# A change to a kernel

A Trainium2 kernel in raw Bass. Each change is traced through the code before it is run; then its result is given, and at the end why.

## The inputs

From the reference program:

~~~python
D_MODEL = 1024
BATCH = 1
SEQ = 256
DEPTH = 2
GRID_W = 64
CTX_LEN = 256
N_MIXERS = 2
NORM_EPS = 1e-6
DN_QK_HEADS = 8
DN_V_HEADS = 16
DN_HEAD_K = 128
DN_HEAD_V = 128
DN_KEY_DIM = DN_QK_HEADS * DN_HEAD_K
DN_VAL_DIM = DN_V_HEADS * DN_HEAD_V
DN_CONV_DIM = 2 * DN_KEY_DIM + DN_VAL_DIM
DN_CONV_K = 5
DN_CHUNK = 64
DN_IN_DIM = DN_CONV_DIM + DN_VAL_DIM + 4 * DN_V_HEADS
DT_MIN = 0.001
DT_MAX = 0.1
ATT_Q_HEADS = 8
ATT_KV_HEADS = 2
ATT_HEAD_DIM = 128
ATT_Q_DIM = ATT_Q_HEADS * ATT_HEAD_DIM
ATT_KV_DIM = ATT_KV_HEADS * ATT_HEAD_DIM
ATT_IN_DIM = ATT_Q_DIM + 2 * ATT_KV_DIM + ATT_Q_DIM
ATT_BLOCK = 128
ROPE_THETA = 10000.0
N_DN_LAYERS = (DEPTH + N_MIXERS - 1) // N_MIXERS
N_ATT_LAYERS = DEPTH // N_MIXERS
F32 = jnp.float32
DEPTH_2 = 1
SSM_INNER = D_MODEL
SSM_HEAD_DIM = 64
SSM_HEADS = SSM_INNER // SSM_HEAD_DIM
SSM_GROUPS = 2
SSM_STATE = 128
SSM_CONV = 5
SSM_CHUNK = 128
SSM_CONV_DIM = SSM_INNER + 2 * SSM_GROUPS * SSM_STATE
RWKV_DIM = D_MODEL // 2
def setup_inputs(seed=0):
    out = dict(first_inputs(seed))
    for name, value in second_inputs(seed + 1).items():
        if name != "x":
            out[name + "_2"] = value
    return out
def setup_inputs(seed=0):
    import zlib
    import numpy as np
    out = dict(_drawn_inputs(seed))
    spreads = {}
    factors = {'norm_g': 6.199,
     'dn_o_norm_g': 8.0,
     'att_q_norm_g': 8.0,
     'att_k_norm_g': 8.0,
     'ssm_conv_b_2': 3.872,
     'ssm_d_2': 25.423,
     'rwkv_w_up_2': 3.593,
     'rwkv_a0_2': 3.328,
     'rwkv_a_up_2': 5.298,
     'rwkv_k_k_2': 101.581,
     'rwkv_k_a_2': 2.794,
     'rwkv_ln_w_2': 4.522,
     'rwkv_ln_b_2': 22.853,
     'hgrn_norm_w_2': 3.966,
     'ssm_norm_w_2': 4.314,
     'norm2_w_2': 2.899}
    for name, (base, spread) in spreads.items():
        noise = np.random.default_rng([zlib.crc32(name.encode()), seed]).standard_normal(out[name].shape)
        drawn = base * np.exp(spread * noise) if base else spread * noise
        out[name] = __import__('jax').numpy.asarray(drawn.astype(out[name].dtype))
    for name, factor in factors.items():
        out[name] = (out[name] * factor).astype(out[name].dtype)
    return out
~~~

## The kernel

This version passes the check below. Parts that the changes do not touch are left out, as marked.

~~~python
import math
from contextlib import ExitStack, contextmanager
import numpy as np
import concourse.bass as bass
from concourse import mybir
F32 = mybir.dt.float32
ALU = mybir.AluOpType
ACT = mybir.ActivationFunctionType
AX = mybir.AxisListType
P = 128
D = 1024
KT = D // P
CTX = 256
SEQ = 256
TOK = CTX + SEQ
TT = TOK // P
CHUNK = 1024
SLOTS = 6
EPS = 1e-6
LEVELS = 7
QK_HEADS = 8
V_HEADS = 16
DN_GROUP = 6
ATT_Q = 8
ATT_KV = 2
# ... lines 26 to 82 left out
    return np.concatenate([np.asarray(m, np.float32) for m in tiles.values()], axis=1)
# ... lines 84 to 90 left out
    return np.concatenate([np.cos(ang), np.sin(ang)], axis=1).astype(np.float32)
# ... lines 92 to 99 left out
def inverse_root(nc, pool, C, x, ready, done, n=1):
    pool.wait_ge(ready, n)
# ... lines 102 to 106 left out
    return last
def spread(nc, C, out, cols, n):
    for i in range(n):
# ... lines 110 to 116 stand in the diff
        self.taken = 0
    def take(self):
        self.taken += 1
        first = self.FIRST + self.SIZE * self.turn
# ... lines 121 to 124 left out
def stage(nc, names):
    with ExitStack() as es:
        words = (names + " act_own dve_own pool_own").split()
        first = sets.take()
        assert len(words) <= Sets.SIZE
# ... lines 130 to 132 left out
        nc.sync.sem_clear(range(first, first + len(words)))
class Stream:
    def __init__(self, nc, w, sbuf, sems):
        self.nc, self.w, self.sbuf, self.sems = nc, w, sbuf, sems
        self.at, self.set, self.ready, self.cleared = 0, 0, 0, 0
    def slot(self, c):
        return self.sbuf[:, self.set, c, :]
    def loaded(self, c):
        return self.sems[self.set][c]
    def load(self, sp, which, c, index):
        src = self.w[bass.ds(index, 1)].rearrange("a p n -> p (a n)")
        sp.dma_start(self.sbuf[:, which, c, :], src).then_inc(self.sems[which][c], 16)
    def begin(self, per_body):
        sp = self.nc.sync
        for c in range(per_body, self.ready):
            sp.wait_ge(self.sems[self.set][c], 16)
        if per_body < self.ready:
            sp.sem_clear(self.some(self.set, per_body, self.ready))
# ... lines 151 to 154 left out
        self.ready = per_body
    def ahead(self, sp, n, offset):
        for c in range(n):
            self.load(sp, 1 - self.set, c, offset + self.at + n + c)
    def some(self, which, lo, hi):
        first = self.sems[which][lo].num
        assert self.sems[which][hi - 1].num == first + hi - 1 - lo
        return range(first, first + hi - lo)
    def turn(self, n):
        self.nc.sync.sem_clear(self.some(self.set, 0, n))
        self.set = 1 - self.set
        self.cleared = sets.taken
    def drain(self):
        for c in range(self.ready):
            self.nc.sync.wait_ge(self.sems[self.set][c], 16)
            self.nc.sync.sem_clear(self.sems[self.set][c])
# ... lines 171 to 182 left out
    def groups(self, count, per_group, s, block, visitors):
        first = self.set
        @block.sync
        def _(sp):
            def visit(g, h, r):
                other = (first + h + 1) % 2
                if not (isinstance(g, int) and g == 0):
                    sp.wait_ge(s["used"], g)
                if isinstance(g, int) and g == count - 1:
                    sp.sem_clear(self.some(other, 0, SLOTS))
# ... lines 193 to 195 left out
            sp.wait_ge(s["used"], count)
            sp.sem_clear(self.some((first + count - 1) % 2, 0, per_group))
        for decorate, run in visitors:
            decorate(run)
    def in_stage(self, count, per_group, summed, block, through=None, between={}):
        first = self.set
        through = through or [per_group * g for g in range(count + 1)]
        @block.sync
        def _(sp):
            for g in range(count):
                other = (first + g + 1) % 2
                if g:
                    sp.wait_ge(summed, through[g])
                if g == count - 1:
                    sp.sem_clear(self.some(other, 0, SLOTS))
# ... lines 211 to 214 left out
            sp.wait_ge(summed, through[count])
            sp.sem_clear(self.some((first + count - 1) % 2, 0, per_group))
    def wait(self, pe, h, r, c):
        pe.wait_ge(self.sems[(self.set + h) % 2][c], r * 16 + 16)
    def chunk(self, h, c):
        return self.sbuf[:, (self.set + h) % 2, c, :]
    def passed(self, count, per_group):
        self.set = (self.set + count) % 2
        self.at += count * per_group
class Beside:
    def __init__(self, nc, st, src, dst, per_body, places, s, n, half_tanh=False):
        self.nc, self.st, self.src, self.dst, self.per_body, self.places, self.s, self.n = nc, st, src, dst, per_body, places, s, n
        self.how = {"func": ACT.Tanh, "scale": 0.5} if half_tanh else {"func": ACT.Copy}
        self.summed = self.copied = self.part = 0
    def sum_tile(self, pe):
# ... lines 230 to 232 left out
        pe.wait_ge(self.st.loaded(c), 16)
        if c >= len(self.places):
            pe.wait_ge(self.s["x_out"], c + 1 - len(self.places))
        accumulate(self.nc, self.places[c % len(self.places)], [self.st.slot(c)[:, P * k:P * k + P] for k in range(KT)],
                   [self.src(k) for k in range(KT)]).then_inc(self.s["x_summed"], 1)
        self.summed += 1
    def products(self, pe, count):
        for at in range(self.part, self.part + count):
            c, k = at // KT, at % KT
            place = self.places[c % len(self.places)]
            if k == 0:
                pe.wait_ge(self.st.loaded(c), 16)
                if c >= len(self.places):
                    pe.wait_ge(self.s["x_out"], c + 1 - len(self.places))
# ... lines 247 to 258 left out
class BesideGroups(Beside):
    per_group = 1
    def products(self, pe, count):
        for at in range(self.part, self.part + count):
# ... lines 263 to 265 left out
            if k == 0:
                self.st.wait(pe, g % 2, g // 2, slot)
                if c >= len(self.places):
                    pe.wait_ge(self.s["x_out"], c + 1 - len(self.places))
# ... lines 270 to 289 left out
def linear(nc, st, bank, count, per_body, src, n_tok, evacuate, k_tiles=KT):
    held = k_tiles if k_tiles < 8 else -(-k_tiles // 8) * 8
    tiles = per_body * 8 // held
    banks = min(8, 2 * tiles)
# ... lines 294 to 298 left out
    with stage(nc, "used summed evacuated") as (s, block):
        def tensor(pe):
            def visit(g, h, r):
                for m in range(tiles):
                    q = h * tiles + m
                    if not (isinstance(g, int) and g * tiles + m < before(q)):
                        pe.wait_ge(s["evacuated"], g * tiles + (m + 1 - before(q)))
                    for k in range(k_tiles):
                        c, b = (m * held + k) // 8, (m * held + k) % 8
                        if b == 0 or k == 0:
                            st.wait(pe, h, r, c)
                        mm = nc.tensor.matmul(bank[q % banks][:, 0:n_tok], st.chunk(h, c)[:, P * b:P * b + P], src(k),
                                              start=(k == 0), stop=(k == k_tiles - 1))
                    mm.then_inc(s["summed"] if m < tiles - 1 else s["used"], 1)
            walk(pe, count, visit)
        def vector(dve):
            def visit(g, h, r):
                for m in range(tiles):
                    if m == tiles - 1:
                        dve.wait_ge(s["used"], g + 1)
                    else:
                        dve.wait_ge(s["summed"], g * (tiles - 1) + (m + 1))
                    evacuate(g * tiles + m, bank[(h * tiles + m) % banks]).then_inc(s["evacuated"], 1)
            walk(dve, count, visit)
# ... lines 323 to 328 stand in the diff
def opening(nc, st, bank, C, h, h_loaded, begin_loads, c_cols, g_cols, bias, mod, u, sc, o_source, o_scale, silu_c, pick, row_sums, row_turn,
            make_front, front_names, buffers, load_held):
    gated, v_t, k_t, state, rn, raw, inv_t, short, eye, lower, half, hc, hs, conv_cols = buffers
    count = 4
    streams = ((0, CTX, 1), (CTX, SEQ, 0))
    sq = gated[:, 0:KT, :]
# ... lines 335 to 354 left out
    with stage(nc, names + front_names) as (s, block):
        front = make_front(s)
        @block.sync
        def _(sp):
            for g in range(count - 1):
                if g:
                    sp.wait_ge(s["used"], 4 * g)
                for c in range(4):
                    st.load(sp, (first + g + 1) % 2, c, st.at + 4 * (g + 1) + c)
            for n in range(2):
                which = (first + n) % 2
                sp.wait_ge(s["used"], 4 * (count - 1 + n))
                if n:
                    sp.sem_clear(st.some(which, 0, SLOTS))
# ... lines 369 to 382 left out
        def _(pe):
            def group(g):
                for p in range(4):
                    st.wait(pe, g % 2, g // 2, p)
# ... lines 387 to 389 left out
                mm.then_inc(s["used"], 4)
# ... lines 391 to 439 left out
        def _(act):
# ... lines 441 to 445 left out
            for g in range(count):
                act.wait_ge(s["used"], 4 * g + 4)
# ... lines 448 to 568 left out
    nc.sync.sem_clear(h_loaded)
    st.at += 4 * count
    st.ready = DN_GROUP
    st.turn(DN_GROUP)
    st.at += DN_GROUP
# ... lines 574 to 580 stand in the diff
        acc = sb("acc", [P, 4, TOK])
        y = sb("y", [P, 4, TOK])
        zs_of = [sb(f"zs{i}", [P, 2, TOK]) for i in range(2)]
        rn = sb("rn", [P, 2, TOK])
        qn = sb("qn", [P, TOK])
        kn = sb("kn", [P, TOK])
        v_t = sb("v_t", [P, TT, 2, P])
        k_t = sb("k_t", [P, TT, P])
        gram_kq = sb("gram_kq", [P, 2, TOK])
        gram, kq = gram_kq[:, 0, :], gram_kq[:, 1, :]
        dec = sb("dec", [P, 2, TOK])
        dec_of = (dec[:, 0, :], dec[:, 1, :], rn[:, 0, :], rn[:, 1, :])
        a_t = sb("a_t", [P, 4, TOK])
        zt = sb("zt", [P, 2, TOK])
        qkd = spare[:, 4:8, :]
        inv_t = sb("inv_t", [P, 4, TOK])
# ... lines 597 to 618 left out
        short = es.enter_context(nc.sbuf_tensor("short", [P, 3 * P], mybir.dt.bfloat16))
# ... lines 620 to 636 left out
        class Front:
# ... lines 638 to 642 left out
            def products(self, pe, count):
                for at in range(self.at, self.at + count):
                    m, k = at // KT, at % KT
                    g = self.index
                    if k == 0:
                        if g is None:
                            pe.wait_ge(st.loaded(m), 48 if m < 4 else 16)
                        else:
                            st.wait(pe, g % 2, g // 2, m)
                        if m >= len(self.places):
                            pe.wait_ge(self.s["raw_out"], self.up("raw_out", m + 1 - len(self.places)))
                        if m == 1 and g is not None and g < 4:
                            pe.wait_ge(self.s["m_added"], 2 * g + 2)
# ... lines 656 to 658 left out
                    if k == KT - 1:
                        mm.then_inc(self.s["proj"], 1)
                self.at += count
            def keep(self, act, link, m):
                act.wait_ge(self.s["proj"], self.up("proj", m + 1))
# ... lines 664 to 669 left out
            def gate(self, act, link, j):
                act.wait_ge(self.s["proj"], self.up("proj", 5 + j))
                bank_m = self.places[(4 + j) % len(self.places)]
                link(nc.scalar.activation(self.zs[:, j, :], bank_m[:, :], ACT.Copy))
                link(nc.scalar.activation(zt[:, j, :], bank_m[:, :], ACT.Tanh, scale=0.5), self.s["gate_in"])
# ... lines 675 to 745 left out
        held = gated[:, KT:2 * KT, :].rearrange("p (c a) t -> p c (a t)", a=2)
# ... lines 747 to 761 left out
        def load_rest(sp, r, p):
            sp.dma_start(held[:, p, :], ada[4 * r + p]).then_inc(m_sems[p], 16)
        front_names = ("proj raw_out conv tanh silu squared ssum mean root spread kq_norm grams kq_done scal rows dec_ready chained "
                       "gate_in")
        opening(nc, st, bank, C, spare, h_loaded, begin_loads, c_cols, g_cols, biases[0], mods[0], u, sc, o_source, o_scale, silu_c, pick,
                row_sums, row_turn, lambda s: Front(s, zs_of[0], hs_of[0]), front_names,
# ... lines 768 to 774 stand in the diff
            first_set = st.set
            @block.sync
            def _(sp):
                for g in range(QK_HEADS - 1):
                    other = (first_set + g + 1) % 2
                    for q in range(8 if g < 4 else 0):
# ... lines 781 to 796 stand in the diff
                        fronts[n - 1] if n else None, lambda name, count: COUNTS[name] * n + count)
            def pool_head(pool, link, n):
                zs, col, front, made, due = head(n)
                more = front is not None
                if more:
                    front.root(pool)
                inverse_root(nc, pool, C, ms[:, :], s["o_mean"], s["o_root"], n + 1)
                o3 = od[:, 0, :, :].rearrange("p t (j e) -> p (t j) e", j=2)
                link(nc.gpsimd.tensor_tensor(o3, o3, ms[:, :].unsqueeze(2).to_broadcast([P, 2 * TT, P]), ALU.mult), s["o_norm"])
                if not more:
                    link(nc.gpsimd.memset(lower[:, :, :, half(0)], 0.0))
            def tensor_head(pe, n):
                zs, col, front, made, due = head(n)
                more = front is not None
# ... lines 811 to 816 stand in the diff
                    return a_t[half(rows), c, P * t + 64 * cols:P * t + 64 * cols + 64]
                if made:
                    made.products(pe, KT // 2)
                for c in (0, 2, 1, 3):
                    if made:
                        pe.wait_ge(s["chained"], made.up("chained", c + 1))
                        pe.wait_ge(s["dec_ready"], made.up("dec_ready", 3 + c // 2 if c < 3 else 4))
                        pe.wait_ge(s["o_out"], 2 * n)
# ... lines 825 to 869 left out
                def rest_sums(r, p0):
                    if r and p0 == 0:
                        pe.wait_ge(s["m_added"], r)
                    for p in (p0, p0 + 1):
                        pe.wait_ge(m_sems[p], 16 * r + 16)
                        row_sums(pe, bank[7], held[:, p, :], p).then_inc(s["m_used"], 1)
                def rest_turn(r):
                    pe.wait_ge(s["m_rows"], r + 1)
                    row_turn(pe, bank[7], mod_rows).then_inc(s["m_turned"], 1)
# ... lines 879 to 932 left out
                ahead(LAST)
                pe.wait_ge(s["low_act"], due("low_act", 1))
                pe.wait_ge(s["low_dve"], due("low_dve", 1))
                for step in range(TT):
                    for d in range(2 if step else 0):
# ... lines 938 to 940 left out
                            pe.wait_ge(s["qs_out"], due("qs_out", 2 * step - 2))
                        at = 2 * P * d
                        nc.tensor.matmul(bank[0][:, at:at + 2 * P], tile(kn, t), state[:, d, :],
# ... lines 944 to 950 stand in the diff
                            pe.wait_ge(s["r_ready"], due("r_ready", r - 1))
                        for j in range(2):
# ... lines 953 to 959 stand in the diff
                        if step == 0:
                            pe.wait_ge(s["qkd_ready"], due("qkd_ready", 4))
                        for j in range(2):
                            mm = nc.tensor.matmul(tile(bank[3 + d], j), tile(qkd[:, 2 * j + d, :], t),
                                                  tile(vn[:, d, :], j), start=True, stop=True)
                        if step < TT - 1:
# ... lines 966 to 972 stand in the diff
                    pe.wait_ge(s["qs_out"], due("qs_out", 2 * TT - 2))
                    front.rows(pe, 0)
                    front.rows(pe, 1)
                    ahead(1)
                    pe.wait_ge(s["s_ready"], due("s_ready", 2 * TT))
                    front.spread(pe)
                    ahead(REST)
                    front.grams(pe)
# ... lines 981 to 986 stand in the diff
                    for t in range(TT):
                        mm = nc.tensor.transpose(tile(bank[3 + j], t), od[:, 0, t, P * j:P * j + P], C("ident"))
                    mm.then_inc(s["o_turned"], 1)
                if more:
# ... lines 991 to 996 stand in the diff
                if made:
                    made.gate(act, link, 1)
# ... lines 999 to 1003 left out
                def rest_rows(r):
                    act.wait_ge(s["m_used"], 4 * r + 4)
                    link(nc.scalar.activation(mod_rows, bank[7][:, :], ACT.Copy), s["m_rows"])
# ... lines 1007 to 1054 left out
                act.wait_ge(s["o_sum"], due("o_sum", 1))
                link(nc.scalar.activation(o_sq, od[:, 0, :, :].rearrange("p t e -> p (t e)"), ACT.Square), s["o_sqd"])
                if more:
# ... lines 1058 to 1061 left out
                    act.wait_ge(s["o_mean"], due("o_mean", 1))
# ... lines 1063 to 1067 left out
            def vector_head(dve, link, n):
                zs, col, front, made, due = head(n)
                more = front is not None
                def output(j):
                    dve.wait_ge(s["o_turned"], due("o_turned", j + 1))
                    link(nc.vector.scalar_tensor_tensor(gated[:, 2 * n + j, :], bank[3 + j][:, :], o_cols, zs[:, j, :],
                                                        ALU.mult, ALU.mult), s["o_out"])
                def rest_add(r):
                    dve.wait_ge(s["m_turned"], r + 1)
                    out, bias = modulation(r)
                    link(nc.vector.tensor_tensor(out, bank[7][:, 0:8].rearrange("p (j c) -> p j c", c=2), bias, ALU.add), s["m_added"])
# ... lines 1079 to 1143 left out
                link(nc.vector.tensor_tensor(od[:, 0, :, :], od[:, 0, :, :], od[:, 1, :, :], ALU.add), s["o_sum"])
                if more:
                    front.silu(dve, link, 2)
                dve.wait_ge(s["o_sqd"], due("o_sqd", 1))
                link(nc.vector.tensor_reduce(ms[:, :], o_sq.rearrange("p (a e) -> p a e", e=P), AX.X, ALU.add))
                link(nc.vector.tensor_scalar(ms[:, :], ms[:, :], 1.0 / P, EPS, ALU.mult, ALU.add), s["o_mean"])
# ... lines 1150 to 1163 left out
            def _(pool):
                link = Chain(pool, s["pool_own"])
                for n in range(QK_HEADS):
                    pool_head(pool, link, n)
            @block.tensor
            def _(pe):
                for n in range(QK_HEADS):
                    tensor_head(pe, n)
            @block.scalar
            def _(act):
                link = Chain(act, s["act_own"])
                for n in range(QK_HEADS):
                    scalar_head(act, link, n)
            @block.vector
            def _(dve):
# ... lines 1179 to 1185 stand in the diff
    with ExitStack() as es:
        sb = lambda name, shape: es.enter_context(nc.sbuf_tensor(name, shape, F32))
        ksq = sb("att_ksq", [P, ATT_KV * TOK])
        qsq = sb("att_qsq", [P, 2, 2 * SEQ])
        rc = sb("att_rc", [P, ATT_KV * TT + 4])
# ... lines 1191 to 1194 left out
        pr = sb("att_pr", [P, 2, 4, TOK])
# ... lines 1196 to 1207 left out
        with stage(nc, names) as (s, block):
# ... lines 1209 to 1217 left out
            def _(pe):
# ... lines 1219 to 1228 left out
                def scores(i, n):
                    if n == 0:
                        pe.wait_ge(s["q_ready"], i + 1)
                    if i == 0 and n == 0:
                        pe.wait_ge(s["k_ready"], ATT_KV)
# ... lines 1234 to 1246 left out
                def outs(i, j):
                    pe.wait_ge(s["turned_out"], 4 * i + 2 * j + 2)
                    if i and j == 0:
                        pe.wait_ge(s["gated"], i)
# ... lines 1251 to 1257 left out
                pe.wait_ge(s["k_sq"], ATT_KV)
                column_sums(nc, C, bank[7], ksq, ATT_KV * TT)
                pe.wait_ge(s["q_sq"], 1)
                column_sums(nc, C, bank[7][:, ATT_KV * TT:], qsq[:, 0, :], 4).then_inc(s["sums"], 1)
                pe.wait_ge(s["v_out"], ATT_KV)
# ... lines 1263 to 1296 left out
            def _(act):
# ... lines 1298 to 1302 left out
                def gate(i):
                    if i:
                        act.wait_ge(s["gated"], i)
                    link(nc.scalar.activation(zt[:, :], z_of(i), ACT.Tanh, scale=0.5), s["tanh"])
# ... lines 1307 to 1341 left out
            def _(dve):
# ... lines 1343 to 1347 left out
                def scaled(i):
                    dve.wait_ge(s["spread"], ATT_KV + i + 1)
# ... lines 1350 to 1376 left out
                dve.wait_ge(s["k_rot"], ATT_KV)
# ... lines 1378 to 1419 left out
def ssd_heads(nc, st, bank, C, cs, src, w_dt, dt_rows, a_rows, loaded, p, sc, conv, conv_bias, d_cols, work, ys, p_rw):
# ... lines 1421 to 1433 left out
    with stage(nc, names) as (s, block):
# ... lines 1435 to 1441 left out
        def _(pe):
            def step_rows():
                pe.wait_ge(*loaded)
# ... lines 1445 to 1816 left out
def rwkv_heads(nc, st, bank, banks, C, cs, ps, lw, aa, kk, y_all, v_all, work, src, beside):
# ... lines 1818 to 1824 left out
    chunk = lambda t, hf: slice(P * t + 64 * hf, P * t + 64 * hf + 64)
# ... lines 1826 to 2196 left out
            link(nc.vector.tensor_tensor(y[:, :, :], y[:, :, :], g_t[:, :, :], ALU.mult), s["ready"])
# ... lines 2198 to 2211 left out
def hgrn_heads(nc, st, bank, banks, C, cs, p, lf, kf, w_cols, yh, work, src, beside, tiles, per_group):
# ... lines 2213 to 2219 left out
    count = tiles // per_group
    share = lambda L: tiles * KT * (L + 1) // steps - tiles * KT * L // steps
    st.begin(per_group)
    with stage(nc, names) as (s, block):
# ... lines 2224 to 2231 left out
        def _(pe):
# ... lines 2233 to 2281 left out
            def output_sums(i):
                pe.wait_ge(s["o_sq"], i + 1)
                pe.wait_ge(s["sd_ready"], min(i + 2, HG))
                column_sums(nc, C, bank[7], osq, ST).then_inc(s["o_sum"], 1)
# ... lines 2286 to 2309 left out
        def _(act):
# ... lines 2311 to 2319 left out
            def output(i):
                act.wait_ge(s["outed"], levels * (i + 1))
                link(nc.scalar.activation(yh[:, i, :].rearrange("p (t e) -> p t e", t=ST), banks[:, 4:6, 0:P], ACT.Copy), s["o_in"])
                if i:
                    act.wait_ge(s["o_sum"], i)
# ... lines 2325 to 2343 left out
        def _(dve):
# ... lines 2345 to 2377 left out
            def mean(i):
                dve.wait_ge(s["o_sum"], i + 1)
# ... lines 2380 to 2408 left out
def start_loads(nc, pairs, sem):
    for dst, src in pairs:
        nc.sync.dma_start(dst, src).then_inc(sem, 16)
    return 16 * len(pairs)
def finish_loads(nc, total, sem):
    nc.sync.wait_ge(sem, total)
    nc.sync.sem_clear(sem)
# ... lines 2416 to 2418 left out
def build(nc, a, out, col_at):
    with ExitStack() as top:
        used = {}
        def sb(name, shape, es=top):
            used[name] = used.get(name, 0) + 1
            return es.enter_context(nc.sbuf_tensor(f"{name}_{used[name]}", shape, F32))
        banks = top.enter_context(nc.psum_tensor("banks", [P, 8, 512], F32))
        bank = [banks[:, i, :] for i in range(8)]
        w_sems = [[top.enter_context(nc.semaphore(f"w{i}_{c}")) for c in range(SLOTS)] for i in range(2)]
        small = top.enter_context(nc.semaphore("small"))
        late = top.enter_context(nc.semaphore("late"))
# ... lines 2430 to 2434 left out
        st = Stream(nc, a["w"], w_ring, w_sems)
        def cc(name, n0=0, n1=None):
            lo, n = col_at[name]
# ... lines 2438 to 2449 left out
        with ExitStack() as es:
            const = sb("const_first", [P, len(FIRST_NAMES) * P], es)
            C, CS = tiles_of(FIRST_NAMES, const)
            gated = sb("gated", [P, 2 * KT, TOK], es)
            mods = [sb(f"mod{i}", [P, 24, 2], es) for i in range(2)]
            with ExitStack() as l0:
# ... lines 2456 to 2467 left out
                start_loads(nc, [(h[:, :, :], a["h"].rearrange("p (k t) -> p k t", k=KT))], late)
                with ExitStack() as e3:
                    work = tail_work(TOK, e3)
                    gs = sb("gs", [P, KT, 2], e3)
                    streams = ((0, CTX, 1), (CTX, SEQ, 0))
                    def gated_add(m, ps, link, done):
# ... lines 2474 to 2477 left out
                    def modulated(s, tail):
                        nxt = mods[1]
                        def first(dve, link):
                            for c in range(2):
                                link(nc.vector.tensor_scalar(gs[:, :, c], nxt[:, 8:16, c], 1.0, None, ALU.add))
                                link(nc.vector.tensor_tensor(gs[:, :, c], gs[:, :, c], cc("norm_g", 8, 16), ALU.mult))
# ... lines 2484 to 2490 stand in the diff
                            for k in range(KT):
                                act.wait_ge(s["scaled"], k + 1)
                                for t0, tn, c in streams:
                                    link(nc.scalar.activation(u[:, k, t0:t0 + tn], u[:, k, t0:t0 + tn], ACT.Identity,
# ... lines 2495 to 2502 stand in the diff
                pqz = sb("pqz", [P, 2 * ATT_Q, SEQ], l1)
                kf = sb("kf", [P, ATT_KV, TOK], l1)
                v_t = sb("v_t1", [P, ATT_KV, TT, P], l1)
                rope = sb("rope", [P, 2 * SEQ], l1)
                loads = start_loads(nc, [(rope[:, :], a["rope"])], small)
                project(nc, st, bank, 2, 4, lambda k: u[:, k, CTX:TOK], SEQ, pqz)
                finish_loads(nc, loads, small)
                attention(nc, st, bank, C, pqz, pkv, cc("qg"), cc("kg"), rope, kf, v_t, gated, lambda k: u[:, k, CTX:TOK])
                with ExitStack() as e3:
                    work = tail_work(SEQ, e3)
                    second = [sb("tail2_" + name, [P] + d, e3) for name, d in (("sq", [2, SEQ]), ("acc", [SEQ]), ("rs", [ST]))]
                    def gated_add(m, ps, link, done):
                        dst = h[:, m, CTX:TOK]
# ... lines 2516 to 2523 left out
                    residual_norm(nc, st, bank, C, 2, 4, lambda k: gated[:, k, 0:SEQ], 8, h, CTX, SEQ, gated_add, work, both,
                                  make=DoubleTail)
# ... lines 2526 to 2538 left out
        C, _ = tiles_of((), None)
# ... lines 2540 to 2543 left out
        with ExitStack() as es:
# ... lines 2545 to 2549 left out
            work = [sb("ssd_" + n, [P] + d, es) for n, d in (
# ... lines 2551 to 2556 left out
            nc.sync.sem_clear(small)
# ... lines 2558 to 2561 left out
        with ExitStack() as es:
# ... lines 2563 to 2566 left out
            with ExitStack() as e3:
# ... lines 2568 to 2578 left out
                nc.sync.sem_clear(late)
                nc.sync.sem_clear(small)
# ... lines 2581 to 2586 left out
            with ExitStack() as e3:
                work = [sb("rw_" + n, [P] + d, e3) for n, d in (
# ... lines 2589 to 2606 left out
        with ExitStack() as es:
            with ExitStack() as e3:
                work = [sb("hg_" + n, [P] + d, e3) for n, d in (
# ... lines 2610 to 2612 left out
        with ExitStack() as es:
            mixer_out(nc, st, bank, C, (ys, yr, yh), early, gates, h, hold, late, tail_work(SEQ, es), u, cc("norm2_w"))
            nc.sync.sem_clear(late)
        with ExitStack() as es:
# ... lines 2617 to 2622 left out
            def stored(s, tail):
                def sync(block):
                    @block.sync
                    def _(sp):
                        for k in range(KT):
                            sp.wait_ge(s["scaled"], k + 1)
                            sp.dma_start(out[:, SEQ * k:SEQ * k + SEQ], u[:, k, CTX:TOK]).then_inc(late, 16)
                        sp.wait_ge(late, 16 * KT)
                        sp.sem_clear(late)
# ... lines 2632 to 2634 left out
def swiglu(nc, st, bank, src, out, th):
    count = FF // 2
    st.begin(4)
    with stage(nc, "used tanh doubled done") as (s, block):
        def tensor(pe):
            def visit(g, h, r):
                if not isinstance(g, int) or g >= 2:
                    pe.wait_ge(s["done"], g * 2 - 2)
                for m in range(4):
                    st.wait(pe, h, r, m)
                    mm = accumulate(nc, bank[4 * h + m][:, 0:SEQ], [st.chunk(h, m)[:, P * k:P * k + P] for k in range(KT)],
                                    [src(k) for k in range(KT)])
                mm.then_inc(s["used"], 1)
            walk(pe, count, visit)
        def scalar(act):
            def visit(g, h, r):
                act.wait_ge(s["used"], g + 1)
# ... lines 2652 to 2674 left out
class NormTail:
    NAMES = "evacuated squared added sums mean root spread scaled"
    def __init__(self, nc, C, s, bank, h, lo, n, work, base=0):
        self.nc, self.C, self.s, self.bank, self.h, self.lo, self.n, self.base = nc, C, s, bank, h, lo, n, base
        self.sq, self.acc, self.rs = work
        self.tiles = n // P
    def tile(self, k):
        return self.h[:, k, self.lo:self.lo + self.n]
    def square(self, act, link, k):
        act.wait_ge(self.s["evacuated"], self.base + k + 1)
# ... lines 2685 to 2693 left out
    def sums(self, pe):
        pe.wait_ge(self.s["added"], KT - 1)
        column_sums(self.nc, self.C, self.bank, self.acc, self.tiles).then_inc(self.s["sums"], 1)
        pe.wait_ge(self.s["root"], 1)
        spread(self.nc, self.C, self.bank, self.rs, self.tiles).then_inc(self.s["spread"], 1)
# ... lines 2699 to 2705 left out
    def scale(self, dve, link, u, g_cols, roots=None):
# ... lines 2707 to 2710 left out
class DoubleTail(NormTail):
# ... lines 2712 to 2721 left out
        link(self.nc.scalar.activation(out, self.tile(k), ACT.Square, scale=self.g_cols[:, k:k + 1]), self.s["second_squared"])
# ... lines 2723 to 2727 left out
    def sums(self, pe):
# ... lines 2729 to 2731 left out
        column_sums(self.nc, self.C, self.bank[:, self.tiles:], self.acc2, self.tiles).then_inc(self.s["sums"], 1)
        pe.wait_ge(self.s["root"], 1)
        spread(self.nc, self.C, self.bank2, self.rs, self.tiles).then_inc(self.s["spread"], 1)
        pe.wait_ge(self.s["second_root"], 1)
        spread(self.nc, self.C, self.bank, self.rs2, self.tiles).then_inc(self.s["second_spread"], 1)
# ... lines 2737 to 2739 left out
    def mean(self, dve, link):
        dve.wait_ge(self.s["sums"], 1)
        first = self.rs[:, 0:self.tiles]
        link(self.nc.vector.tensor_scalar(first, self.bank[:, 0:self.tiles], 1.0 / D, EPS, ALU.mult, ALU.add), self.s["mean"])
        dve.wait_ge(self.s["root"], 1)
        link(self.nc.vector.tensor_tensor(self.rs2[:, :], first, first, ALU.mult))
        link(self.nc.vector.scalar_tensor_tensor(self.rs2[:, :], self.bank[:, self.tiles:2 * self.tiles], 1.0 / D, self.rs2[:, :],
# ... lines 2747 to 2763 stand in the diff
        def _(pool):
# ... lines 2765 to 2786 stand in the diff
                                              start=(k == 0), stop=(k == KT - 1))
                mm.then_inc(s["used"], 1)
        @block.scalar
        def _(act):
# ... lines 2791 to 2793 left out
            if "scalar" in more:
                more["scalar"](act, link)
        @block.vector
        def _(dve):
            link = Chain(dve, s["dve_own"])
            if "first" in more:
                more["first"](dve, link)
# ... lines 2801 to 2808 stand in the diff
            tail.mean(dve, link)
            more["vector"](dve, link)
        if "sync" in more:
            more["sync"](block)
    st.passed(groups, per_body)
def mixer_out(nc, st, bank, C, branches, early, gates, h, hold, reloaded, work, u, g_cols):
    banks = 6
    units = [(b, m) for b in range(4) for m in range(KT)]
    through = [0, 4, 8, 16, 24, 28, 32]
    st.begin(4)
    with stage(nc, "used mixed " + NormTail.NAMES) as (s, block):
        tail = NormTail(nc, C, s, bank[7], h, CTX, SEQ, work, 3 * KT)
        def reload(sp):
            sp.wait_ge(s["evacuated"], KT)
            sp.dma_start(early, hold).then_inc(reloaded, 16)
        st.in_stage(6, 4, s["used"], block, through, {3: reload})
# ... lines 2825 to 2828 left out
        def _(pe):
            for q, (b, m) in enumerate(units):
                if q >= banks:
                    pe.wait_ge(s["evacuated"], q + 1 - banks)
                per_chunk = 2 if b in (1, 2) else 1
                g, c = divmod((0, 8, 12, 16)[b] + m // per_chunk, 4)
                st.wait(pe, g % 2, g // 2, c)
                k_tiles = KT // per_chunk
# ... lines 2837 to 2842 left out
                mm.then_inc(s["used"], 1)
# ... lines 2844 to 2850 left out
        def _(dve):
            link = Chain(dve, s["dve_own"])
            for q, (b, m) in enumerate(units):
# ... lines 2854 to 2857 left out
                dve.wait_ge(s["used"], q + 1)
                if b < 3:
                    link(nc.vector.scalar_tensor_tensor(own, own if b else early[:, m, :], 1.0, ps, ALU.add, ALU.mult), s["evacuated"])
# ... lines 2861 to 2863 left out
                    link(nc.vector.scalar_tensor_tensor(tail.tile(m), ps, 0.5, tail.tile(m), ALU.mult, ALU.add), s["evacuated"])
# ... lines 2865 to 2870 left out
def fm(w, cols=None):
    k, m = w.shape
    return w.reshape(k // P, P, m // P, P).transpose(2, 1, 0, 3).reshape(m // P, P, k)
# ... lines 2874 to 2877 left out
def half_chunks(w):
    k, m = w.shape
    t = w.reshape(4, P, m // P, P).transpose(2, 0, 1, 3).reshape(-1, 8, P, P)
    return t.transpose(0, 2, 1, 3).reshape(-1, P, CHUNK)
def row_chunks(w):
    k, m = w.shape
    return w.reshape(k // 256, 2, P, m // 512, 512).transpose(3, 0, 2, 1, 4).reshape(-1, P, CHUNK)
def vec(v):
    return np.asarray(v).reshape(-1, P).T
def layout(x):
    f = lambda n: np.asarray(x[n])
    w_in = f("dn_w_in")[0]
    heads = []
    for h in range(QK_HEADS):
        at = [1024 + P * h, P * h, 2048 + 2 * P * h, 2048 + 2 * P * h + P, 4096 + 2 * P * h, 4096 + 2 * P * h + P]
        heads.append(np.concatenate([w_in[:, c:c + P] for c in at], axis=1))
# ... lines 2894 to 2900 stand in the diff
    order = [t for h in range(QK_HEADS) for t in (8 + h, h, 16 + 2 * h, 17 + 2 * h)]
    conv = conv[order].transpose(1, 0, 2).reshape(P, 160)
    parts = {"c": np.stack([vec(x["c"]), vec(x["c_ctx"])], axis=2).reshape(P, 16), "norm_g": vec(x["norm_g"]),
# ... lines 2904 to 2906 left out
    col_at, at = {}, 0
# ... lines 2908 to 2911 left out
    both = np.concatenate([f("ctx")[0], f("x")[0]], axis=0)
    arrays = {
        "w": np.concatenate(stream, axis=0),
        "h": both.T.reshape(KT, P, TOK).transpose(1, 0, 2).reshape(P, KT * TOK),
# ... lines 2916 to 2962 left out
~~~

## The check

Each version is built for the chip and then run in the instruction-level simulator with its race detector on. The run must end, and the outputs must be finite and agree with the reference within bounds. A version can fail by a data race, a semaphore race, a deadlock, NaN or inf, wrong values, a read of memory that it has not written, or a refusal by the build. The simulator fills memory that was never written with NaN and refuses most reads of bytes that still belong to an earlier tile. The race detector takes semaphore waits and drains, with what follows from them, as order. Queue order serves between TensorE's matmuls and transposes, except in the row-tile case below; on another engine it does not order a compute instruction's write after an earlier compute instruction's read, whatever the distance. It also counts as data races, when nothing orders them, two engines on one PSUM bank and 32-partition quadrant, reads included; two matmuls from different row tiles of one tiling mode into one bank and quadrant; and two Pool instructions in which different Q7 cores both read or both write the same 16 partitions, the cores being counted from each operand's start partition. A wait on an engine's compute instruction covers its earlier compute instructions. Most reads of SBUF or PSUM bytes last written under another tensor's name are refused, padding included.

## Change 1, to the kernel above

~~~diff
--- before.py
+++ after.py
@@ -110,7 +110,7 @@
         last = nc.tensor.transpose(out[:, P * i:P * i + P], cols[:, i:i + 1].to_broadcast([P, P]), C("ident"))
     return last
 class Sets:
-    SIZE = 58
+    SIZE = 60
     FIRST = 120
     def __init__(self):
         self.turn = 0
@@ -323,6 +323,7 @@
             dve.wait_ge(s["evacuated"], count * tiles)
         st.groups(count, per_body, s, block, ((block.tensor, tensor), (block.vector, vector)))
     st.passed(count, per_body)
+OUT_BEGUN, OUT_GROUP, OUT_BANKS = 3, 5, (6, 7, 5, 0, 1, 2, 3, 4)
 G, NGC, BETA, NEG_EG, EG, BEND, GL = range(7)
 QUANT = 7
 PER_HEAD = QUANT * 4 * TT
@@ -574,7 +575,8 @@
 def delta_heads(nc, st, bank, banks, C, CS, u, sc, conv_cols, o_source, o_scale, gated, spare, h_loaded, begin_loads, c_cols, g_cols, biases,
                 mods, ada, m_sems):
     order = ((0, 1, 2, 3), (1, 0, 3, 2))
-    LAST, SCAN, REST = 1, (((0, 2, 3), (3, 3, 3), (3, 3, 3), (4, 3, 0)), ((0, 2, 2), (3, 2, 2), (3, 3, 3), (4, 3, 0))), 2
+    LAST, SCAN, REST = 1, (((0, 2, 3), (3, 3, 3), (3, 3, 3), (4, 3, 0)), ((0, 2, 2), (3, 2, 2), (3, 3, 3), (4, 3, 0)),
+                                ((0, 3, 3), (3, 3, 2), (3, 3, 2), (3, 3, 0))), 2
     with ExitStack() as es:
         sb = lambda name, shape: es.enter_context(nc.sbuf_tensor(name, shape, F32))
         raw = sb("raw", [P, 4, 2, SEQ + 4])
@@ -768,7 +770,7 @@
                 (gated, v_t, k_t, state, rn, raw, inv_t, short, eye, lower, half, hc, hs_of[0], conv_cols), lambda sp, p: load_rest(sp, 0, p))
         names = ("a_done p_ready bc_done t_ready t_turned t_out turned turned_out off_sum off_act off_dve whole_act whole_dve "
                  "low_sum low_act low_dve qkd_ready z_ready ks_done qs_done r_ready qs_out x_done vn_ready os_done s_ready "
-                 "o_sum o_sqd o_mean o_root o_norm o_turned o_out m_used m_rows m_turned m_added ")
+                 "o_sum o_sqd o_mean o_root o_norm o_turned o_out m_used m_rows m_turned m_added begun ")
         st.begin(DN_GROUP)
         with stage(nc, names + front_names) as (s, block):
             fronts = [Front(s, zs_of[(n + 1) % 2], hs_of[(n + 1) % 2], n) for n in range(QK_HEADS - 1)]
@@ -781,16 +783,18 @@
                         if 8 * g + q + 4 < 32:
                             sp.wait_ge(s["m_used"], 8 * g + q + 1)
                             load_rest(sp, 2 * g + 1 + q // 4, q % 4)
-                    if g == QK_HEADS - 2:
-                        sp.wait_ge(s["proj"], DN_GROUP * g)
-                        sp.sem_clear(st.some(other, 0, SLOTS))
                     for c in range(DN_GROUP):
                         sp.wait_ge(s["proj"], DN_GROUP * g + c + 1)
                         st.load(sp, other, c, st.at + DN_GROUP * (g + 1) + c)
-                sp.sem_clear(st.some((first_set + QK_HEADS - 2) % 2, 0, DN_GROUP))
+                last_set = (first_set + QK_HEADS) % 2
+                sp.sem_clear(st.some(last_set, 0, SLOTS))
+                for c in range(OUT_GROUP):
+                    st.load(sp, last_set, c, st.at + DN_GROUP * QK_HEADS + c)
                 sp.wait_ge(s["m_added"], 8)
                 for p in range(4):
                     sp.sem_clear(m_sems[p])
+                sp.wait_ge(s["begun"], OUT_BEGUN)
+                sp.sem_clear(st.some(1 - last_set, 0, DN_GROUP))
             def head(n):
                 hs = hs_of[n % 2]
                 return (zs_of[n % 2], lambda q, c, t: col_of(hs, q, c, t), fronts[n] if n < QK_HEADS - 1 else None,
@@ -811,6 +815,26 @@
                 def ahead(count):
                     if more:
                         front.products(pe, count)
+                    else:
+                        out_part(count)
+                def out_product(m, k):
+                    mm = nc.tensor.matmul(bank[OUT_BANKS[m]][:, :], st.chunk(1, 2 * m + k // KT)[:, P * (k % KT):P * (k % KT) + P],
+                                          gated[:, k, :], start=(k == 0), stop=(k == 2 * KT - 1))
+                    return mm
+                def out_part(count):
+                    for at in range(out_at[0], out_at[0] + count):
+                        m, k = divmod(at, 2 * KT - 2)
+                        if k % KT == 0:
+                            st.wait(pe, 1, (QK_HEADS - 1) // 2, 2 * m + k // KT)
+                        out_product(m, k)
+                    out_at[0] += count
+                def out_rest():
+                    pe.wait_ge(s["o_out"], due("o_out", 2))
+                    for m in range(OUT_BEGUN):
+                        for k in (2 * KT - 2, 2 * KT - 1):
+                            mm = out_product(m, k)
+                        mm.then_inc(s["begun"], 1)
+                out_at = [0]
                 def block_of(a, n, hb):
                     return a[half(hb), 64 * n:64 * n + 64]
                 def a_block(c, t, rows, cols):
@@ -944,7 +968,7 @@
                                          start=True, stop=True).then_inc(s["ks_done"], 1)
                         nc.tensor.matmul(bank[1][:, at:at + 2 * P], tile(qn, t), state[:, d, :],
                                          start=True, stop=True).then_inc(s["qs_done"], 1)
-                    ahead(SCAN[n >= 4][step][0])
+                    ahead(SCAN[(n >= 4) + (not more)][step][0])
                     for d in range(2):
                         r, t = 2 * step + d, order[d][step]
                         if step:
@@ -953,7 +977,7 @@
                             mm = nc.tensor.matmul(tile(bank[2], 2 * d + j), tile(inv_t[:, 2 * j + d, :], t),
                                                   tile(resid[:, d, :], j) if step else v_t[:, t, j, :], start=True, stop=True)
                         mm.then_inc(s["x_done"], 1)
-                    ahead(SCAN[n >= 4][step][1])
+                    ahead(SCAN[(n >= 4) + (not more)][step][1])
                     for d in range(2):
                         r, t = 2 * step + d, order[d][step]
                         pe.wait_ge(s["vn_ready"], due("vn_ready", r + 1))
@@ -966,7 +990,7 @@
                             mm = nc.tensor.matmul(bank[3 + d][:, 2 * P:4 * P], k_t[:, t, :], ve[:, d, :],
                                                   start=True, stop=True)
                         mm.then_inc(s["os_done"], 1)
-                    ahead(SCAN[n >= 4][step][2])
+                    ahead(SCAN[(n >= 4) + (not more)][step][2])
                 if more:
                     front.sums(pe)
                     ahead(REST)
@@ -981,6 +1005,7 @@
                     ahead(REST)
                     pe.wait_ge(s["kq_done"], front.up("kq_done", 2))
                 else:
+                    ahead(OUT_BEGUN * (2 * KT - 2) - out_at[0])
                     pe.wait_ge(s["s_ready"], due("s_ready", 2 * TT))
                 pe.wait_ge(s["o_norm"], due("o_norm", 1))
                 for j in range(2):
@@ -991,6 +1016,8 @@
                     front.rows(pe, 2)
                     front.rows(pe, 3)
                     ahead((DN_GROUP - 1) * KT - front.at)
+                else:
+                    out_rest()
             def scalar_head(act, link, n):
                 zs, col, front, made, due = head(n)
                 more = front is not None
@@ -1179,7 +1206,8 @@
                 link = Chain(dve, s["dve_own"])
                 for n in range(QK_HEADS):
                     vector_head(dve, link, n)
-        st.passed(QK_HEADS - 1, DN_GROUP)
+        st.passed(QK_HEADS, DN_GROUP)
+        st.ready = OUT_GROUP
 def attention(nc, st, bank, C, pqz, pkv, qg, kg, rope, kf, v_t, gated, src):
     pairs = ATT_Q // 2
     st.begin(4)
@@ -2484,7 +2512,7 @@
                         def vector(dve, link):
                             for k in range(KT):
                                 link(nc.vector.tensor_tensor(u[:, k, :], h[:, k, :], bank[7][:, :], ALU.mult), s["scaled"])
-                            dve.wait_ge(s["used"], KT + 1)
+                            dve.wait_ge(s["used"], KT + 1 - OUT_BEGUN)
                             for c in range(2 * ATT_KV):
                                 link(nc.vector.tensor_copy(pkv[:, c, :], bank[c][:, :]))
                         def scalar(act, link):
@@ -2495,8 +2523,8 @@
                                                               bias=nxt[:, k, c:c + 1], scale=gs[:, k, c:c + 1]),
                                          s["made"] if t0 else None)
                         return {"first": first, "vector": vector, "scalar": scalar}
-                    residual_norm(nc, st, bank, C, 4, 4, lambda k: gated[:, k, :], 16, h, 0, TOK, gated_add, work, modulated, late,
-                                  then=lambda k: u[:, k, :])
+                    residual_norm(nc, st, bank, C, 2, OUT_GROUP, lambda k: gated[:, k, :], 16, h, 0, TOK, gated_add, work, modulated, late,
+                                  then=lambda k: u[:, k, :], begun=OUT_BEGUN, places=OUT_BANKS, through=[0, 3, 5])
                 nc.sync.sem_clear(late)
             with ExitStack() as l1:
                 mod = mods[1]
@@ -2747,17 +2775,17 @@
                                                  ALU.mult, ALU.mult))
         link(self.nc.vector.tensor_scalar(self.rs2[:, :], self.rs2[:, :], EPS, None, ALU.add), self.s["second_mean"])
         dve.wait_ge(self.s["spread"], 1)
-def residual_norm(nc, st, bank, C, count, per_body, src, k_tiles, h, lo, n, gate, work, finish, loaded=None, make=NormTail, then=None):
+def residual_norm(nc, st, bank, C, count, per_body, src, k_tiles, h, lo, n, gate, work, finish, loaded=None, make=NormTail, then=None,
+                  begun=0, places=(0, 1, 2, 3, 4, 5, 0, 1), through=None):
     held = -(-k_tiles // 8) * 8
     tiles = per_body * 8 // held
-    banks = 6
     st.begin(per_body)
     with stage(nc, "used made " + make.NAMES) as (s, block):
         tail = make(nc, C, s, bank[7], h, lo, n, work)
-        through = [tiles * g for g in range(count + 1)]
+        through = through or [tiles * g for g in range(count + 1)]
         groups = count
         if then is not None:
-            groups, through = count + 1, through + [KT + 1]
+            groups, through = count + 1, through + [KT + 1 - begun]
         st.in_stage(groups, per_body, s["used"], block, through)
         more = finish(s, tail)
         @block.gpsimd
@@ -2765,22 +2793,22 @@
             tail.root(pool)
         @block.tensor
         def _(pe):
-            for m in range(KT):
-                if m >= banks:
-                    pe.wait_ge(s["evacuated"], m + 1 - banks)
+            for m in range(begun, KT):
+                if places[m] in places[:m]:
+                    pe.wait_ge(s["evacuated"], places.index(places[m]) + 1)
                 for k in range(k_tiles):
-                    at = m * held + k
+                    at = (m - begun) * held + k
                     g, c = divmod(at // 8, per_body)
                     if at % 8 == 0:
                         st.wait(pe, g % 2, g // 2, c)
-                    mm = nc.tensor.matmul(bank[m % banks][:, 0:n], st.chunk(g % 2, c)[:, P * (at % 8):P * (at % 8) + P], src(k),
+                    mm = nc.tensor.matmul(bank[places[m]][:, 0:n], st.chunk(g % 2, c)[:, P * (at % 8):P * (at % 8) + P], src(k),
                                           start=(k == 0), stop=(k == k_tiles - 1))
                 mm.then_inc(s["used"], 1)
             tail.sums(pe)
             if then is not None:
                 for k in range(KT):
                     pe.wait_ge(s["made"], k + 1)
-                    for c in range(per_body):
+                    for c in range(2 * ATT_KV):
                         if k == 0:
                             st.wait(pe, count % 2, count // 2, c)
                         mm = nc.tensor.matmul(bank[c][:, 0:n], st.chunk(count % 2, c)[:, P * k:P * k + P], then(k),
@@ -2801,8 +2829,9 @@
             if loaded is not None:
                 dve.wait_ge(loaded, 16)
             for m in range(KT):
-                dve.wait_ge(s["used"], m + 1)
-                gate(m, bank[m % banks], link, s["evacuated"])
+                if m >= begun:
+                    dve.wait_ge(s["used"], m + 1 - begun)
+                gate(m, bank[places[m]], link, s["evacuated"])
                 if m:
                     tail.add(dve, link, m - 1)
             tail.add(dve, link, KT - 1)
@@ -2894,7 +2923,7 @@
     ada = f("ada_w")
     att = f("att_w_in")[0]
     stream = [row_chunks(ada[0][:, 0:2 * D]), fm(np.concatenate(heads, axis=1)), fm_tiles(f("dn_w_out")[0]),
-              fm(att[:, 1024:1536]), fm(att[:, 0:1024]), fm(att[:, 1536:2560]), fm(f("att_w_out")[0])]
+              fm(att[:, 1024:1536]), np.zeros((1, P, CHUNK), np.float32), fm(att[:, 0:1024]), fm(att[:, 1536:2560]), fm(f("att_w_out")[0])]
     stream += second_stream(f)
     stream.append(np.zeros((SLOTS, P, CHUNK), np.float32))
     conv = f("dn_conv_w")[0].T.reshape(32, P, 5)
~~~

### Trace

1. The hunks, in order.
- `SIZE = 60`: semaphore numbers per set.
- `OUT_BEGUN, OUT_GROUP, OUT_BANKS = 3, 5, (6, 7, 5, 0, ...)`: new constants.
- `SCAN` gains a third row for the last head.
- `names` gains `begun`.
- The sync block loses the clear before group 7, and gains a clear, five loads into `last_set`, a wait on `begun` and a clear of the other set.
- `out_product`, `out_part` and `out_rest` do matmuls from `gated` into banks 6, 7, 5. The `ahead` calls pick the new row.
- `st.passed(QK_HEADS, DN_GROUP)` and `st.ready = OUT_GROUP`.
- `residual_norm` takes `begun`, `places` and `through`; its counts of `used` move.
- The stream gains one zero chunk after `att[:, 1024:1536]`.

2. Does the semaphore set fit? `names` holds 13 + 13 + 12 = 38 words, `front_names` 18, the three own words 3: 59, at most 60. The old total was 58, equal to the old SIZE, so the count agrees with the assert. Two sets would occupy 120 to 239, below the 256 that the Trainium skill gives per core.

3. Stream positions in `delta_heads`. Call the starting set F and the starting position A. At g = 0 group 1 goes to F+1; at g = 3 group 4 goes to F; at g = 6 group 7 goes to F+1 from A+42, after `proj` reaches 37 to 42. Groups 1, 3, 5, 7 bring each F+1 semaphore to 16, 32, 48, 64 now that the clear is gone. `st.wait(pe, 1, (QK_HEADS - 1) // 2, ...)` waits on F+1 for 3*16+16 = 64. It matches. Group 5's reads ended at `proj` 36, before these loads.

4. `last_set = (first_set + 8) % 2` is F. Its groups 0, 2, 4, 6 were all waited for by TensorE before `proj` 42, which sync has awaited, so the clear of six semaphores is ordered. Five loads then fetch A+48 to A+52, output chunks 6 to 10. The wait on `begun` 3 precedes the clear of F+1, and `begun` follows the three tiles' last matmuls, so every 64 wait is over. All six slots of F+1 were waited for: 2m + k//8 for m = 0..2 covers 0 to 5.

5. The products. LAST gives 1 at each call; row 2 gives 6, then 14, 22 and 28 by the end of the four steps. `ahead(3 * 14 - out_at[0])` gives the rest, for 42. `divmod(at, 14)` keeps k in 0..13, the earlier heads' tiles. Are `gated` 12 and 13 written first? `pe.wait_ge(s["o_out"], 2 * n)` asks for 14 at n = 7 and stands ahead of `ahead(LAST)`. k = 14 and 15 follow `due("o_out", 2)`. That wait comes after the `o_turned` increments, so DVE's `output` can proceed and no cycle forms.

6. Do banks 6, 7, 5 collide with other users? The printed scan uses banks 0 to 4, and the transposes banks 3 and 4. Bank 7's row sums end with `m_added` 8. `made.gate(act, link, 1)` reads a front bank early in the head; the matmul of LAST follows other cross-engine waits whose lines are left out, as is `places`. Printed lines show no collision. Each of the three open groups has its own bank, so one `start` cannot clear another's bits.

7. `residual_norm`, first call. Set F, position A+48, `ready` 5, so `begin(5)` has no excess slot to wait for. `through` becomes [0, 3, 5] + [6]. m = 3 reads chunks 0, 1 of group 0; m = 4 reads 2, 3; m = 5 reads slot 4 of group 0 and slot 0 of group 1; m = 7 ends at slot 4 of group 1. Group 0 is done at `used` 3, group 1 at 5. The `then` tiles take it to 6, and the vector wait `KT + 1 - OUT_BEGUN` is 6. Group 1's load into F+1 follows the clear after `begun`.

8. Evacuation. For m < 3 DVE has no wait on `used` in this stage; sync waited for `begun` 3 in the previous block, and the new stage follows that block. The banks of `OUT_BANKS` are all distinct, so no `evacuated` wait is needed. `then` writes banks 0 to 3 after `made`, which follows DVE's evacuation and scaling. In the default call, `places.index(places[m]) + 1` for m = 6 and 7 gives 1 and 2, the old values.

9. Group 2 of the same stage: does every loaded slot get a reader's wait? `st.in_stage(groups, per_body, ...)` has per_body 5, and 2 * 5 output chunks leave group 2 as the four attention chunks plus the new zero chunk. The load lines of `in_stage` are left out, but group 0 and group 1 need slot 4, so five are loaded per group. Group 2 goes to set F, slots 0 to 4, after `used` 3. Slot 4's semaphore goes from 16 to 32 when the zero chunk lands.

10. TensorE waits on group 2 by `for c in range(2 * ATT_KV):`, thus c = 0..3. Slot 4 at 32 is never waited for by it. The printed end of sync is `sp.wait_ge(summed, through[count])`, value 6, then `sp.sem_clear(self.some((first + count - 1) % 2, 0, per_group))`: set F, slots 0 to 4. Does `used` 6 imply the zero chunk's completion? It implies slots 0 to 3 only. The Trainium skill's DMA page states that DMAs on one issuing engine do not complete in FIFO order and that only the full 16 shows arrival, so the earlier loads do not cover slot 4.

11. Might a later line cover it? `begin(4)` in `project` waits for slot 4, but of set F+1 (group 3), since `st.passed(3, 5)` moves the set to F+1. That is a different semaphore. Elsewhere the printed code waits before such clears, as in `begin` and `drain`. So the clear of F's semaphore 4 is unordered with its DMA's increments; a late increment could survive the clear and meet a later wait on that slot.

12. The next position: A+48+15 is `att[:, 0:1024]`, as the zero chunk aligns the stream. Values are consistent.

13. Weighing. Arithmetic, banks and dependencies close on the printed lines; the remaining fault is the padding load's semaphore, cleared with no wait on it. The simulated transfer likely finishes in time, so values would be right, yet order by semaphores is absent on every schedule. The forecast is a semaphore race at that clear, with doubt over the four left-out lines of `in_stage` and over the detector's treatment of a clear after an unobserved increment.

Verdict before the run: it fails with a semaphore race (chance of passing: 30 in 100).

### Result

The version failed with a semaphore race.

~~~text
SemaphoreRace: SP (I-11205) clears semaphore 110:w1_4 from 32 to 0 but is not ordered after these increments of it, which may then land after it:
  SP (I-11196) (incremented it to 32)
~~~

## Trying a fix

Steps 10 and 11 found this: `w1_4` is slot 4 of set F, likely raised to 32 by the zero chunk at I-11196 and cleared at I-11205 after `used` 6. TensorE must await 32 before that count, as it already does for slots 0 to 3.

~~~diff
--- before.py
+++ after.py
@@ -2809,4 +2809,7 @@
                 for k in range(KT):
                     pe.wait_ge(s["made"], k + 1)
+                    if k == 0:
+                        for c in range(2 * ATT_KV, per_body):
+                            st.wait(pe, count % 2, count // 2, c)
                     for c in range(2 * ATT_KV):
                         if k == 0:
~~~

With `per_body` 5 and `count` 2 the new loop waits once, on slot 4 of set F for 32. The matmul that raises `used` to 6 follows that wait, so the clear is ordered after the increment. The load is issued at `used` 3, before this point, so no cycle arises. No semaphore or space is added. A bank conflict in the left-out lines of the last head could still show, but the run reached this later stage. Chance of passing: 85 in 100.

The patched version passed the check.

The run confirms that TensorE's wait on slot 4 orders the clear; the patched version was not run on a chip. The patch cures the fault and keeps the whole change. The first `then` product now also awaits a chunk that it does not read. "TensorE must await 32" is too strong: a sync `wait_ge` on slot 4 ahead of the last `sem_clear` in `in_stage` would serve. The load lines of `in_stage`, on which the try rests, are left out.

## Why change 1 failed

The rule, as the message gives it, is that a clear has to be ordered after the increments that it is meant to take away. Before the change `per_body` was 4 and the reader ran `for c in range(per_body)`, so each loaded slot was waited for.

On a chip a late increment could survive the clear and let a later slot-4 wait pass early; that damage is likely rare and not run.

The trace in hindsight. The forecast was right. Step 10 decided it, and step 9's count from 16 to 32 holds. Steps 9 and 13 leaned on the left-out load lines of `in_stage`; the message bears out the fifth load and shows that the detector objects to a clear after an unobserved increment. Step 11's `begin(4)` inside `project` is also unprinted. Step 6 left bank use in left-out lines open; the patched version passed with no change to those banks, which settles that doubt in the simulator only.

To carry over. When a change pads a load group so that its chunks outnumber those its reader waits for, check that the clear of each padding chunk's semaphore is ordered after some engine's wait for that chunk's full count.
